# A change to a kernel

A Trainium2 kernel in raw Bass. Each change is traced through the code before it is run; then its result is given, and at the end why.

## The inputs

From the reference program:

~~~python
D_MODEL = 1024
BATCH = 1
SEQ = 256
DEPTH = 1
EPS = 1e-6
ROPE_THETA = 500000.0
Q_BLOCK = 128
MLA_HEADS = 8
MLA_Q_LORA = 256
MLA_KV_LORA = 128
MLA_NOPE = 64
MLA_ROPE = 32
MLA_V = 64
DSA_HEADS = 8
DSA_HEAD_DIM = 64
DSA_ROT = DSA_HEAD_DIM // 4
IDX_HEADS = 8
IDX_DIM = 64
IDX_ROT = IDX_DIM // 4
TOPK_MAX = 256
N_EXPERTS = 32
TOP_K = 4
D_FF = 1024
SWIGLU_LIMIT = 7.0
SWIGLU_ALPHA = 1.702
EXPERT_BLOCK = 256
IN_SPLITS = (MLA_Q_LORA, MLA_KV_LORA, MLA_ROPE,
             DSA_HEADS * DSA_HEAD_DIM, DSA_HEAD_DIM, DSA_HEAD_DIM,
             IDX_HEADS * IDX_DIM, IDX_DIM, IDX_HEADS,
             D_MODEL, D_MODEL)
D_IN = 256 + 128 + 32 + 512 + 64 + 64 + 512 + 64 + 8 + D_MODEL + D_MODEL
kernel_name = 'hybrid_mla_dsa_gated_moe_block'
_drawn_inputs = setup_inputs
def setup_inputs(seed: int = 0) -> dict:
    key = jax.random.key(seed)
    ks = jax.random.split(key, 20)
    f32 = jnp.float32
    L = DEPTH
    def nrm(k, shape, scale):
        return jax.random.normal(k, shape, f32) * scale
    def gain(k, shape):
        return 1.0 + 0.1 * jax.random.normal(k, shape, f32)
    return {
        'x': nrm(ks[0], (BATCH, SEQ, D_MODEL), 1.0),
        'positions': jnp.tile(jnp.arange(SEQ, dtype=jnp.int32)[None, :], (BATCH, 1)),
        'attn_norm_g': gain(ks[1], (L, D_MODEL)),
        'w_in': nrm(ks[2], (L, D_MODEL, D_IN), D_MODEL ** -0.5),
        'mla_q_norm_g': gain(ks[3], (L, MLA_Q_LORA)),
        'mla_w_uq': nrm(ks[4], (L, MLA_Q_LORA, MLA_HEADS * (MLA_NOPE + MLA_ROPE)), MLA_Q_LORA ** -0.5),
        'mla_kv_norm_g': gain(ks[5], (L, MLA_KV_LORA)),
        'mla_w_ukv': nrm(ks[6], (L, MLA_KV_LORA, MLA_HEADS * (MLA_NOPE + MLA_V)), MLA_KV_LORA ** -0.5),
        'w_branch_mla': nrm(ks[7], (L, MLA_HEADS * MLA_V, D_MODEL), (MLA_HEADS * MLA_V) ** -0.5),
        'w_branch_dsa': nrm(ks[8], (L, DSA_HEADS * DSA_HEAD_DIM, D_MODEL), (DSA_HEADS * DSA_HEAD_DIM) ** -0.5),
        'w_out': nrm(ks[9], (L, D_MODEL, D_MODEL), D_MODEL ** -0.5),
        'ffn_norm_g': gain(ks[10], (L, D_MODEL)),
        'router_w': nrm(ks[11], (L, D_MODEL, N_EXPERTS), D_MODEL ** -0.5),
        'router_b': nrm(ks[12], (L, N_EXPERTS), 0.01),
        'w_gate_up': nrm(ks[13], (L, N_EXPERTS, D_MODEL, 2 * D_FF), D_MODEL ** -0.5),
        'b_gate_up': nrm(ks[14], (L, N_EXPERTS, 2 * D_FF), 0.02),
        'w_down': nrm(ks[15], (L, N_EXPERTS, D_FF, D_MODEL), D_FF ** -0.5),
        'b_down': nrm(ks[16], (L, N_EXPERTS, D_MODEL), 0.02),
        'final_norm_g': gain(ks[17], (D_MODEL,)),
    }
def setup_inputs(seed=0):
    import zlib
    import numpy as np
    out = dict(_drawn_inputs(seed))
    spreads = {}
    factors = {'b_gate_up': 5.161, 'b_down': 5.973}
    for name, (base, spread) in spreads.items():
        noise = np.random.default_rng([zlib.crc32(name.encode()), seed]).standard_normal(out[name].shape)
        drawn = base * np.exp(spread * noise) if base else spread * noise
        out[name] = __import__('jax').numpy.asarray(drawn.astype(out[name].dtype))
    for name, factor in factors.items():
        out[name] = (out[name] * factor).astype(out[name].dtype)
    return out
~~~

## The kernel

This version passes the check below. Parts that the changes do not touch are left out, as marked.

~~~python
from contextlib import ExitStack
import numpy as np
import concourse.bass as bass
from concourse import mybir
ALU = mybir.AluOpType
ACT = mybir.ActivationFunctionType
AXX = mybir.AxisListType.X
F32 = mybir.dt.float32
F32R = mybir.dt.float32r
I32 = mybir.dt.int32
P = 128
TOKENS, D = 256, 1024
TT = TOKENS // P
EPS = 1e-6
# ... lines 15 to 17 left out
HEADS = 8
Q_LORA, KV_LORA, NOPE, ROPE, V_DIM = 256, 128, 64, 32, 64
QK = NOPE + ROPE
HD, ROT = 64, 16
# ... lines 22 to 28 left out
EXPERTS, EXP_K, FF = 32, 4, 1024
LIMIT, ALPHA = 7.0, 1.702
SLOTS = 64
CHUNKS = TOKENS // SLOTS
TABLE = EXPERTS * (CHUNKS + 1)
KC = D // P
BLK = 512
UNIT = KC * BLK
RING = 6
FRONT_UNITS = 13
# ... lines 39 to 41 left out
GU_COLS = [0, FF, BLK, FF + BLK]
Z_UNITS = [[(C_QI, 512)], [(C_KB, 128), (C_KI, HD + HEADS)], [(C_QB, 512)], [(0, C_QB)]]
BATCHES = [(0, (0, 2, 4, 6)), (0, (1, 3, 5, 7)),
           (1, (0, 2)), (1, (1, 3)), (1, (4, 6)), (1, (5, 7))]
CONST = {"ident": P, "ident2": SLOTS, "before": P, "ones": P, "slot": P, "causal": P, "invfreq": ROPE // 2}
# ... lines 47 to 62 left out
def build(nc, x, positions, attn_norm_g, w_in, mla_q_norm_g, mla_w_uq, mla_kv_norm_g, mla_w_ukv,
# ... lines 64 to 67 left out
    with ctx:
        def sb(name, shape, dt=F32, scope=ctx):
            return scope.enter_context(nc.sbuf_tensor(name, shape, dt))
        def sem(name):
            return ctx.enter_context(nc.semaphore(name))
        cst = sb("cst", [P, sum(CONST.values())])
        xs = sb("x_res", [P, TT, D])
        gain = sb("gain", [P, D])
        bias_gu = sb("bias_gu", [P, EXPERTS, 16])
        raw = sb("raw", [P, RING, UNIT])
        stat = sb("stat", [P, 16])
# ... lines 79 to 84 left out
        hT = fb("hT", [P, KC, TOKENS])
        area_k = fb("area_k", [P, HEADS * TOKENS])
        z_qi = area_k[:, 0:4 * TOKENS].rearrange("p (t n) -> p t n", t=TT)
        dsaT = area_k[:, 0:4 * TOKENS].rearrange("p (j t) -> p j t", j=4)
        c_qT = area_k[:, 4 * TOKENS:6 * TOKENS].rearrange("p (c t) -> p c t", c=2)
        c_kvT = area_k[:, 6 * TOKENS:7 * TOKENS]
        diag = area_k[:, 7 * TOKENS:8 * TOKENS].rearrange("p (t n) -> p t n", t=TT)
        kmT = area_k[0:QK, :].rearrange("p (h t) -> p h t", h=HEADS)
        z_kv = fb("z_kv", [P, TT, 200])
        z_qb = fb("z_qb", [P, TT, 512])
        z_ml = fb("z_ml", [P, TT, C_QB])
        sgT = fb("sgT", [P, KC, 2, TOKENS])
        qT = fb("qT", [P, 4, TOKENS])
        kT = fb("kT", [P, TOKENS])
        kk = fb("kk", [P, TT, 2, HD])
# ... lines 100 to 102 left out
        allow = fb("allow", [P, TT, TOKENS])
        area_p = fb("area_p", [P, 4 * BLK])
        prob = area_p[:, 0:2 * BLK].rearrange("p (b n) -> p b n", b=2)
        probT = area_p[:, 2 * BLK:4 * BLK].rearrange("p (b n) -> p b n", b=2)
        k_ml = area_p[:, 0:TT * HEADS * QK].rearrange("p (t h d) -> p t h d", t=TT, h=HEADS)
        q_ml = fb("q_ml", [P, TT, HEADS, QK])
        v_ml = fb("v_ml", [P, TT, HEADS, V_DIM])
        bgu = h2[0:EXPERTS, :, :].rearrange("p t n -> p (t n)")
        qmT = h2[0:QK, :, :].rearrange("p t n -> p (t n)").rearrange("p (h t) -> p h t", h=HEADS)
        rstd_row = fb("rstd_row", [P, TOKENS])
        g_in = fb("g_in", [P, KC])
        g_q = fb("g_q", [P, 2])
        g_kv = fb("g_kv", [P, 1])
        pos_i = fb("pos_i", [P, TT], I32)
# ... lines 117 to 128 left out
        mx = fb("mx", [P, 2, 4])
        den = fb("den", [P, 2, 4])
        rw = fb("rw", [P, KC, EXPERTS])
        rb = fb("rb", [P, EXPERTS])
# ... lines 133 to 138 left out
        mlaT = q_ml_flat[:, 0:4 * TOKENS].rearrange("p (j t) -> p j t", j=4)
# ... lines 140 to 155 left out
        B = [ctx.enter_context(nc.psum_tensor(f"bank{i}", [P, BLK], F32)) for i in range(8)]
        ZB, TB, SB, VB = B[0:2], B[2:4], B[4:6], B[6:8]
        ACC, MM, PREP, GUT = B[0:4], B[4:6], B[6], B[7]
        def const(name, rows=P):
            a = CONST_AT[name]
            return cst[0:rows, a:a + CONST[name]]
# ... lines 162 to 169 stand in the diff
        out_done = sem("out_done")
        act_step = sem("act_step")
        dve_step = sem("dve_step")
        pool_step = sem("pool_step")
        x_sq = sem("x_sq")
        x_ms = sem("x_ms")
        x_rt = sem("x_rt")
        diag_ok = sem("diag_ok")
        xT_ps = sem("xT_ps")
        rstd_ps = sem("rstd_ps")
        hT_ok = sem("hT_ok")
# ... lines 181 to 183 left out
        bgu_ps = sem("bgu_ps")
        bgu_ok = sem("bgu_ok")
        z_ps = sem("z_ps")
        z_ok = sem("z_ok")
        qi_rot = sem("qi_rot")
        qi_ps = sem("qi_ps")
# ... lines 190 to 200 left out
        up_a = sem("up_a")
        up_d = sem("up_d")
        ml_rot = sem("ml_rot")
        qb_rot = sem("qb_rot")
# ... lines 205 to 207 left out
        g_ps = sem("g_ps")
        g_ok = sem("g_ok")
        s_ps = sem("s_ps")
        s_mx = sem("s_mx")
        p_ex = sem("p_ex")
        p_ok = sem("p_ok")
        pT_ps = sem("pT_ps")
        pT_ok = sem("pT_ok")
        pv_ps = sem("pv_ps")
        pv_ok = sem("pv_ok")
        qd_ps = sem("qd_ps")
        qd_ok = sem("qd_ok")
# ... lines 220 to 274 left out
        def unit3(n, cols=BLK):
            return unit(n)[:, 0:KC * cols].rearrange("p (c n) -> p c n", c=KC)
        U_UP, U_G, U_BR, U_WO = 4, 5, 9, 11
# ... lines 278 to 310 left out
            def step(ins):
                n[0] += 1
                ins.then_inc(signal, 1)
                eng.wait_ge(signal, n[0])
            return step
# ... lines 316 to 322 stand in the diff
                done = raw_in[n % RING]
                if n < 4 and n != 1:
                    c0, w = Z_UNITS[n][0]
                    sp.dma_start(unit3(n, w), w_in_v[:, :, c0:c0 + w]).then_inc(done, 16)
                elif n == 1:
                    at = 0
                    for c0, w in Z_UNITS[1]:
                        sp.dma_start(unit3(1, 200)[:, :, at:at + w], w_in_v[:, :, c0:c0 + w]).then_inc(done, 16)
                        at += w
                elif n == U_UP:
                    sp.dma_start(up_kv, w_ukv_v).then_inc(done, 16)
                    sp.dma_start(up_q, w_uq_v).then_inc(done, 16)
                elif n < U_BR:
                    c0 = GATES_AT + (n - U_G) * BLK
                    sp.dma_start(unit3(n), w_in_v[:, :, c0:c0 + BLK]).then_inc(done, 16)
                elif n < U_WO:
                    sp.dma_start(br_w[n - U_BR], w_br_v[n - U_BR]).then_inc(done, 16)
                else:
                    c0 = (n - U_WO) * BLK
                    sp.dma_start(unit3(n), w_out_v[:, :, c0:c0 + BLK]).then_inc(done, 16)
            def load_expert(e, u):
                if u < 4:
                    c0 = GU_COLS[u]
                    to = raw[:, slot_of(u), :].rearrange("p (c n) -> p c n", c=KC)
# ... lines 347 to 353 stand in the diff
                load_expert(0, u)
            sp.wait_ge(n_ok, 1)
            items = sp.value_load(n_items[0:1, 0:1], min_val=EXPERTS, max_val=EXPERTS * CHUNKS)
# ... lines 357 to 361 left out
            for t in range(TT):
                sp.wait_ge(o_ok, t + 1)
                sp.dma_start(out[0, t * P:(t + 1) * P, :], xs[:, t, :]).then_inc(out_done, 16)
            sp.wait_ge(out_done, 16 * TT)
        @block.tensor
        def _(pe):
            def gemm(o, lhs, rhs, n, start=True):
                for c in range(n):
# ... lines 370 to 376 stand in the diff
                    tr = pe.transpose(B[2 + c // 2][:, a:a + P], xs[:, t, c:D:KC], ident)
                tr.then_inc(xT_ps, 1)
            pe.wait_ge(diag_ok, TT)
# ... lines 380 to 394 stand in the diff
                landed_front(pe, n)
# ... lines 396 to 403 stand in the diff
                t, heads = BATCHES[b % 6]
                w = P * (t + 1)
                for m, h in enumerate(heads):
                    mm = pe.matmul(SB[b % 2][:, m * w:(m + 1) * w], q(h, t), k(h, w), start=True, stop=True)
                mm.then_inc(signal, 1)
            def pair_q(h, t):
                return qT[HD * (h % 2):HD * (h % 2) + HD, h // 2, t * P:(t + 1) * P]
            def pair_k(h, w):
                return kT[HD * (h % 2):HD * (h % 2) + HD, 0:w]
            def turn_pairs(zq, signal):
                for j in range(4):
                    for t in range(TT):
                        a = (j % 2) * TOKENS + t * P
                        tr = pe.transpose(TB[j // 2][:, a:a + P], zq[:, t, j * P:(j + 1) * P], ident)
                    if j % 2:
                        tr.then_inc(signal, 1)
                for t in range(TT):
                    tr = pe.transpose(VB[0][:, t * P:(t + 1) * P], kk[:, t, :, :].rearrange("p a d -> p (a d)"), ident)
                tr.then_inc(signal, 1)
            g_n = 0
            def gate_block():
                nonlocal g_n
                n = U_G + g_n // 4
                if g_n % 4 == 0:
# ... lines 428 to 442 stand in the diff
            for b in range(6):
# ... lines 444 to 450 stand in the diff
                                      z_ml[:, t, c:Q_LORA:2], ident)
            tr.then_inc(c_ps, 1)
            for t in range(TT):
# ... lines 454 to 460 stand in the diff
            n = 0
            for t in range(TT):
                at = slice(t * P, (t + 1) * P)
                if t:
                    pe.wait_ge(up_a, 2)
# ... lines 466 to 478 left out
            for j in range(4):
                for src, out_ok in ((q_ml, mq_ok), (k_ml, mk_ok)):
                    if j:
                        pe.wait_ge(out_ok, j)
                    for h in (2 * j, 2 * j + 1):
                        for t in range(TT):
                            a = (h % 2) * TOKENS + t * P
                            tr = pe.transpose(TB[n % 2][0:QK, a:a + P], src[:, t, h, :], ident)
                    tr.then_inc(mT_ps, 1)
# ... lines 488 to 527 stand in the diff
            pe.wait_ge(s_mx, 12)
            for mc in range(KC):
                if mc >= 2:
                    pe.wait_ge(br_ok, 2 * (mc - 1) - 1)
                for i, o in enumerate((mlaT, dsaT)):
                    mm = gemm(SB[mc % 2][:, i * TOKENS:(i + 1) * TOKENS],
# ... lines 534 to 654 left out
            scatter(0, items)
            scatter(1, items)
# ... lines 657 to 676 stand in the diff
            act.wait_ge(x_ms, 1)
            act.activation(stat[:, 4:6], stat[:, 2:4], ACT.Sqrt).then_inc(x_rt, 1)
# ... lines 679 to 689 left out
            for j in range(2):
                act.wait_ge(qi_ps, j + 1)
                act.copy(qT[:, 2 * j:2 * j + 2, :].rearrange("p j t -> p (j t)"), TB[j][:, :]).then_inc(qi_ok, 1)
# ... lines 693 to 703 stand in the diff
                step(act.activation(probT[:, 0, 0:KV_LORA], z_ml[:, t, Q_LORA:Q_LORA + KV_LORA],
                                    ACT.Square, accum_out=stat[:, 9 + t:10 + t]))
# ... lines 706 to 717 stand in the diff
            act.wait_ge(idx_ac, 6)
            for t in range(TT):
                act.wait_ge(up_ps, 2 * t + 1)
                q_flat = q_ml[:, t, :, :].rearrange("p h d -> p (h d)")
                act.activation(q_flat[:, 0:BLK], SB[0][:, :], ACT.Copy, scale=stat[:, 11 + t:12 + t]).then_inc(up_a, 1)
                act.activation(q_flat[:, BLK:768], SB[1][:, 0:256], ACT.Copy, scale=stat[:, 11 + t:12 + t]).then_inc(up_a, 1)
                act.wait_ge(up_ps, 2 * t + 2)
                for j in range(2):
                    src = VB[j][:, :].rearrange("p (h d) -> p h d", h=4)
                    act.activation(k_ml[:, t, 4 * j:4 * j + 4, 0:NOPE], src[:, :, 0:NOPE], ACT.Copy,
                                   scale=stat[:, 13 + t:14 + t]).then_inc(up_a, 1)
            gate_evac()
            gate_evac()
# ... lines 731 to 759 stand in the diff
            act.wait_ge(br_ps, KC)
            act.dma_start(bd, b_down[0]).then_inc(bd_in, 16)
            for t in range(TT):
                act.wait_ge(x1_ok, 2 * t + 2)
                step(act.activation(h2[:, t, :], xs[:, t, :], ACT.Square, accum_out=stat[:, t:t + 1]))
                act.copy(stat[:, 6:7], stat[:, t:t + 1]).then_inc(f_sq, 1)
                act.wait_ge(f_ms, t + 1)
                act.activation(stat[:, 4 + t:5 + t], stat[:, 2 + t:3 + t], ACT.Sqrt).then_inc(f_rt, 1)
            act.wait_ge(h2_ok, TT)
            for j in range(2):
                act.dma_start(gain[:, j * BLK:(j + 1) * BLK],
                              final_norm_g[j * BLK:(j + 1) * BLK].partition_broadcast(P)).then_inc(gain_in, 16)
            for j in range(4):
                act.wait_ge(h2T_ps, j + 1)
                t, a = j // 2, (j % 2) * 4
                act.copy(h2T[:, a:a + 4, t * P:(t + 1) * P], B[4 + j][:, :].rearrange("p (c t) -> p c t", c=4)).then_inc(h2T_ok, 1)
            act.wait_ge(lg_mx, 1)
            for t in range(TT):
                ex = act.activation(r_b[:, t, :], lg[:, t, :], ACT.Exp, bias=r_s[:, t, 0:1])
            ex.then_inc(lg_ex, 1)
# ... lines 780 to 845 left out
        def _(dve):
            step = stepper(dve, dve_step)
            def rotate(view, heads, half, every, temps, step, eng):
                ta, tb = (x[:, :, 0:heads, 0:2 * half] for x in temps)
                shape = [P, TT, heads, half]
                cos = trig[:, 0, :, 0:16:every].unsqueeze(2).to_broadcast(shape)
                sin = trig[:, 1, :, 0:16:every].unsqueeze(2).to_broadcast(shape)
                neg = nsin[:, :, 0:16:every].unsqueeze(2).to_broadcast(shape)
                x1, x2 = view[:, :, :, 0:half], view[:, :, :, half:2 * half]
                eng.tensor_tensor(ta[:, :, :, 0:half], x1, cos, ALU.mult)
                eng.tensor_tensor(ta[:, :, :, half:2 * half], x2, cos, ALU.mult)
# ... lines 857 to 864 stand in the diff
                last = dve.tensor_scalar(ang[:, 0, t, :], const("invfreq"), pos_f[:, t:t + 1], None, ALU.mult)
            step(last)
# ... lines 867 to 872 left out
            for _ in range(3):
                part = float((np.float32(rest).view(np.uint32) & np.uint32(0xFFFFF000)).view(np.float32))
                rest -= part
# ... lines 876 to 896 stand in the diff
            dve.wait_ge(z_ok, 2)
            step(rotate(z_qi[:, :, :].rearrange("p t (h d) -> p t h d", h=HEADS)[:, :, :, 0:ROT], HEADS, ROT // 2, 2, (ropa, ropb), step, dve))
            dve.wait_ge(z_ok, 4)
# ... lines 900 to 905 stand in the diff
                dve.wait_ge(idx_rl, b + 1)
                for m, h in enumerate(heads):
                    src = prob[:, b % 2, m * w:(m + 1) * w]
# ... lines 909 to 918 left out
                last = dve.tensor_tensor(score[:, t, t * P:(t + 1) * P], score[:, t, t * P:(t + 1) * P], const("causal"), ALU.add)
            step(last)
            def topk():
                for t in range(TT):
                    w = P * (t + 1)
                    sc, wk = score[:, t, 0:w], work[:, t, 0:w]
                    for r in range(TOPK // 8):
                        step(dve.max(top8[:, t, :], sc if r == 0 else wk))
                        if r < TOPK // 8 - 1:
                            step(dve.match_replace(wk, top8[:, t, :], sc if r == 0 else wk, REMOVED))
                        if r % 3 == 2:
                            yield
                    over, same, count = (pick[:, j, 0:w] for j in range(3))
                    thr = top8[:, t, 7:8]
                    dve.tensor_scalar(over, sc, thr, 0.0, ALU.is_gt, ALU.add, accum_out=cnt[:, t:t + 1])
                    step(dve.tensor_scalar(same, sc, thr, None, ALU.is_equal))
                    dve.tensor_tensor_scan(count, same, same, 0.0, ALU.add, ALU.max)
                    step(dve.tensor_scalar(cnt[:, t:t + 1], cnt[:, t:t + 1], -1.0, float(TOPK), ALU.mult, ALU.add))
                    step(dve.scalar_tensor_tensor(out=same, in0=count, scalar=cnt[:, t:t + 1], in1=same, op0=ALU.is_le, op1=ALU.mult))
                    step(dve.tensor_tensor(over, over, same, ALU.add))
                    step(dve.tensor_scalar(allow[:, t, 0:w], over, -1.0, -NEG, ALU.add, ALU.mult))
                    step(dve.tensor_tensor(allow[:, t, t * P:(t + 1) * P], allow[:, t, t * P:(t + 1) * P], const("causal"), ALU.add))
                    yield
# ... lines 942 to 944 left out
            for c in range(2):
                dve.wait_ge(c_ps, 1)
                last = dve.tensor_scalar(c_qT[:, c, :], TB[0][:, c * TOKENS:(c + 1) * TOKENS], g_q[:, c:c + 1], None, ALU.mult)
            last.then_inc(c_ok, 1)
            dve.wait_ge(c_ps, 2)
            dve.tensor_scalar(c_kvT[:, :], TB[1][:, 0:TOKENS], g_kv[:, 0:1], None, ALU.mult).then_inc(c_ok, 1)
# ... lines 951 to 956 stand in the diff
                for j in range(2):
                    src = VB[j][:, :].rearrange("p (h d) -> p h d", h=4)
                    dve.tensor_scalar(v_ml[:, t, 4 * j:4 * j + 4, :], src[:, :, NOPE:NOPE + V_DIM],
                                      stat[:, 13 + t:14 + t], None, ALU.mult).then_inc(up_d, 1)
# ... lines 961 to 996 stand in the diff
                sg = sgT[:, mc, :, :].rearrange("p a t -> p (a t)")
                dve.tensor_tensor(sg, sg, SB[mc % 2][:, :], ALU.mult).then_inc(br_ok, 1)
                dve.wait_ge(br_ok, 2 * mc + 1)
                dve.tensor_tensor(mT[:, mc, :], sg[:, 0:TOKENS], sg[:, TOKENS:2 * TOKENS], ALU.add).then_inc(br_ok, 1)
            for t in range(TT):
                for n in range(2):
# ... lines 1003 to 1008 stand in the diff
                step(dve.reciprocal(stat[:, t:t + 1], stat[:, 4 + t:5 + t]))
                dve.scalar_tensor_tensor(out=h2[:, t, :], in0=xs[:, t, :], scalar=stat[:, t:t + 1], in1=gain[:, :],
# ... lines 1011 to 1015 left out
            for t in range(TT):
                last = dve.tensor_scalar(r_s[:, t, 0:1], top8[:, t, 0:1], -1.0, None, ALU.mult)
# ... lines 1018 to 1103 left out
                low_act(1)
                low(11)
                split_x(i + 2)
# ... lines 1107 to 1113 stand in the diff
                    at = slice(n * BLK, (n + 1) * BLK)
                    dve.tensor_tensor(xs[:, t, at], xs[:, t, at], ACC[2 * t + n][:, :], ALU.add).then_inc(y_ok, 1)
                dve.wait_ge(y_sq, t + 1)
                dve.tensor_scalar(stat[:, 2 + t:3 + t], stat[:, t:t + 1], 1.0 / D, EPS, ALU.mult, ALU.add).then_inc(y_ms, 1)
# ... lines 1118 to 1123 left out
        def _(pool):
            step = stepper(pool, pool_step)
            def rotate(view, heads, half, every):
                ta, tb = (x[:, :, 0:heads, 0:2 * half] for x in (ropc, ropd))
                shape = [P, TT, heads, half]
                cos = trig[:, 0, :, 0:16:every].unsqueeze(2).to_broadcast(shape)
                sin = trig[:, 1, :, 0:16:every].unsqueeze(2).to_broadcast(shape)
                neg = nsin[:, :, 0:16:every].unsqueeze(2).to_broadcast(shape)
                x1, x2 = view[:, :, :, 0:half], view[:, :, :, half:2 * half]
                pool.tensor_tensor(ta[:, :, :, 0:half], x1, cos, ALU.mult)
                pool.tensor_tensor(ta[:, :, :, half:2 * half], x2, cos, ALU.mult)
                pool.tensor_tensor(tb[:, :, :, 0:half], x2, neg, ALU.mult)
# ... lines 1136 to 1141 stand in the diff
            step(rotate(z_ml[:, :, Q_LORA + KV_LORA:C_QB].unsqueeze(2), 1, ROPE // 2, 1))
            for t in range(TT):
                last = pool.tensor_copy(k_ml[:, t, :, NOPE:QK],
                                        z_ml[:, t, Q_LORA + KV_LORA:C_QB].unsqueeze(1).to_broadcast([P, HEADS, ROPE]))
# ... lines 1146 to 1158 stand in the diff
                for half in range(2):
                    pool.wait_ge(prod_ok, 2 * i + (half + 1))
                    pool.wait_ge(sig2_ok, 2 * i + (half + 1))
# ... lines 1162 to 1178 left out
~~~

## The check

Each version is built for the chip and then run in the instruction-level simulator with its race detector on. The run must end, and the outputs must be finite and agree with the reference within bounds. A version can fail by a data race, a semaphore race, a deadlock, NaN or inf, wrong values, a read of memory that it has not written, or a refusal by the build. The simulator fills memory that was never written with NaN and refuses most reads of bytes that still belong to an earlier tile. The race detector takes semaphore waits and drains, with what follows from them, as order. Queue order serves between TensorE's matmuls and transposes, except in the row-tile case below; on another engine it does not order a compute instruction's write after an earlier compute instruction's read, whatever the distance. It also counts as data races, when nothing orders them, two engines on one PSUM bank and 32-partition quadrant, reads included; two matmuls from different row tiles of one tiling mode into one bank and quadrant; and two Pool instructions in which different Q7 cores both read or both write the same 16 partitions, the cores being counted from each operand's start partition. A wait on an engine's compute instruction covers its earlier compute instructions. Most reads of SBUF or PSUM bytes last written under another tensor's name are refused, padding included.

## Change 1, to the kernel above

~~~diff
--- before.py
+++ after.py
@@ -162,8 +162,9 @@
         ident = const("ident")
         x_in = sem("x_in")
         cst_in = sem("cst_in")
+        early_in = sem("early_in")
         small_in = sem("small_in")
-        SMALL = 16 * 10
+        SMALL = 16 * 5
         bd_in = sem("bd_in")
         gain_in = sem("gain_in")
         raw_in = [sem(f"raw_in{i}") for i in range(RING)]
@@ -316,7 +317,13 @@
         block = ctx.enter_context(nc.Block())
         @block.sync
         def _(sp):
-            sp.dma_start(xs[:, :, :], x[0].rearrange("(t p) d -> p t d", p=P)).then_inc(x_in, 16)
+            for t in range(TT):
+                sp.dma_start(xs[:, t, :], x[0, t * P:(t + 1) * P, :]).then_inc(x_in, 16)
+            sp.dma_start(cst[:, :], consts).then_inc(cst_in, 16)
+            sp.dma_start(g_in[:, :], attn_norm_g[0].rearrange("(p c) -> p c", c=KC)).then_inc(early_in, 16)
+            for t in range(TT):
+                sp.dma_start(pos_i[:, t:t + 1], positions[0, t * P:(t + 1) * P].rearrange("(p a) -> p a", a=1))\
+                    .then_inc(early_in, 16)
             def load_front(n):
                 if n >= RING:
                     used_up(sp, n - RING)
@@ -347,7 +354,19 @@
                     sp.dma_start(to, w_gu_v[e, :, :, c0:c0 + BLK]).then_inc(raw_in[slot_of(u)], 16)
                 else:
                     sp.dma_start(raw[:, slot_of(u), :], w_dn_v[e, u - 4]).then_inc(raw_in[slot_of(u)], 16)
-            for n in range(FRONT_UNITS):
+            load_front(0)
+            load_front(1)
+            sp.dma_start(bgu, b_gate_up[0]).then_inc(small_in, 16)
+            sp.dma_start(g_q[:, :], mla_q_norm_g[0].rearrange("(p c) -> p c", c=2)).then_inc(small_in, 16)
+            sp.dma_start(g_kv[:, :], mla_kv_norm_g[0].rearrange("(p c) -> p c", c=1)).then_inc(small_in, 16)
+            sp.dma_start(rw[:, :, :], router_w[0].rearrange("(p c) n -> p c n", c=KC)).then_inc(small_in, 16)
+            sp.dma_start(rb[:, :], router_b[0].partition_broadcast(P)).then_inc(small_in, 16)
+            load_front(2)
+            load_front(3)
+            for j in range(2):
+                sp.dma_start(gain[:, j * BLK:(j + 1) * BLK],
+                             ffn_norm_g[0, j * BLK:(j + 1) * BLK].partition_broadcast(P)).then_inc(gain_in, 16)
+            for n in range(4, FRONT_UNITS):
                 load_front(n)
             for u in range(UNITS):
                 used_up(sp, FRONT_UNITS + u - RING)
@@ -370,7 +389,7 @@
                     mm = pe.matmul(o, lhs(c), rhs(c), start=start and c == 0, stop=c == n - 1)
                 return mm
             pe.wait_ge(cst_in, 16)
-            pe.wait_ge(x_in, 16)
+            pe.wait_ge(x_in, 16 * TT)
             for c in range(KC):
                 for t in range(TT):
                     a = (c % 2) * TOKENS + t * P
@@ -380,15 +399,7 @@
             for t in range(TT):
                 mm = pe.matmul(B[6][:, t * P:(t + 1) * P], const("ones"), diag[:, t, :], start=True, stop=True)
             mm.then_inc(rstd_ps, 1)
-            pe.wait_ge(small_in, SMALL)
-            for u in range(4):
-                for c in range(4):
-                    a = GU_COLS[u] + c
-                    j = (u * 4 + c) * EXPERTS
-                    tr = pe.transpose(B[7][:, j:j + EXPERTS], bgu[:, a:GU_COLS[u] + BLK:4], ident[0:EXPERTS, 0:EXPERTS])
-            tr.then_inc(bgu_ps, 1)
             z_n = 0
-            pe.wait_ge(hT_ok, KC)
             def z_unit(n):
                 nonlocal z_n
                 w = sum(c for _, c in Z_UNITS[n])
@@ -396,8 +407,11 @@
                 for t in range(TT):
                     if z_n >= 2:
                         pe.wait_ge(z_ok, z_n - 1)
-                    mm = gemm(ZB[t][:, 0:w], lambda c: hT[:, c, t * P:(t + 1) * P],
-                              lambda c: unit3(n, w)[:, c, :], KC)
+                    for c in range(KC):
+                        if z_n == 0:
+                            pe.wait_ge(hT_ok, c + 1)
+                        mm = pe.matmul(ZB[t][:, 0:w], hT[:, c, t * P:(t + 1) * P], unit3(n, w)[:, c, :],
+                                       start=c == 0, stop=c == KC - 1)
                     mm.then_inc(z_ps, 1)
                     z_n += 1
             def scores(b, q, k, signal):
@@ -428,15 +442,23 @@
                     landed_front(pe, n)
                 if g_n >= 2:
                     pe.wait_ge(g_ok, g_n - 1)
+                else:
+                    pe.wait_ge(z_ok, 7 + g_n)
                 a = (g_n % 4) * P
                 mm = gemm(ZB[g_n % 2][:, 0:TOKENS], lambda c: unit3(n)[:, c, a:a + P], lambda c: hT[:, c, :], KC)
                 mm.then_inc(g_ps, 1)
                 g_n += 1
             z_unit(0)
             z_unit(1)
+            pe.wait_ge(small_in, SMALL)
+            for u in range(4):
+                for c in range(4):
+                    a = GU_COLS[u] + c
+                    j = (u * 4 + c) * EXPERTS
+                    tr = pe.transpose(B[7][:, j:j + EXPERTS], bgu[:, a:GU_COLS[u] + BLK:4], ident[0:EXPERTS, 0:EXPERTS])
+            tr.then_inc(bgu_ps, 1)
             z_unit(2)
             pe.wait_ge(qi_rot, 1)
-            pe.wait_ge(hT_ok, KC + 1)
             turn_pairs(z_qi, qi_ps)
             z_unit(3)
             pe.wait_ge(qi_ok, 3)
@@ -444,7 +466,13 @@
                 if b >= 2:
                     pe.wait_ge(idx_rl, b - 1)
                 scores(b, pair_q, pair_k, idx_ps)
+                if b in (1, 3):
+                    gate_block()
+            pe.wait_ge(qb_rot, 1)
+            turn_pairs(z_qb, qd_ps)
+            gate_block()
             pe.wait_ge(z_ok, 8)
+            pe.wait_ge(qd_ok, 3)
             for c in range(2):
                 for t in range(TT):
                     tr = pe.transpose(TB[0][:, c * TOKENS + t * P:c * TOKENS + (t + 1) * P],
@@ -454,7 +482,7 @@
                 tr = pe.transpose(TB[1][:, t * P:(t + 1) * P], z_ml[:, t, Q_LORA:Q_LORA + KV_LORA], ident)
             tr.then_inc(c_ps, 1)
             gate_block()
-            gate_block()
+            pe.wait_ge(bgu_ok, 1)
             landed_front(pe, U_UP)
             pe.wait_ge(c_ok, 2)
             pe.wait_ge(idx_rl, 6)
@@ -488,40 +516,45 @@
                     n += 1
             pe.wait_ge(mq_ok, 4)
             pe.wait_ge(mk_ok, 4)
-            def attend(first, q, k, v):
-                for b in range(first, first + 6):
-                    if b >= 2:
-                        pe.wait_ge(s_mx, b - 1)
-                    scores(b, q, k, s_ps)
+            def scores_of(b):
+                if b >= 2:
+                    pe.wait_ge(s_mx, b - 1)
+                if b < 6:
+                    scores(b, lambda h, t: qmT[:, h, t * P:(t + 1) * P], lambda h, w: kmT[:, h, 0:w], s_ps)
+                else:
+                    scores(b, pair_q, pair_k, s_ps)
+            def turn_probs(b):
+                pe.wait_ge(p_ok, b + 1)
+                if b >= 2:
+                    pe.wait_ge(pT_ok, b - 1)
+                for m in range(4):
+                    tr = pe.transpose(TB[b % 2][:, m * P:(m + 1) * P], prob[:, b % 2, m * P:(m + 1) * P], ident)
+                tr.then_inc(pT_ps, 1)
+            def values(b):
+                t, heads = BATCHES[b % 6]
+                pe.wait_ge(pT_ok, b + 1)
+                if b in (6, 8):
+                    pe.wait_ge(pv_ok, t + 1)
+                for m in range(4):
+                    h = heads[m // (t + 1)]
+                    kt = m % (t + 1)
+                    half = V_DIM * (h % 2)
+                    v = v_ml[:, kt, h, :] if b < 6 else z_kv[:, kt, HD:2 * HD]
+                    mm = pe.matmul(VB[t][half:half + V_DIM, (h // 2) * P:(h // 2 + 1) * P], v,
+                                   probT[:, b % 2, m * P:(m + 1) * P], start=kt == 0, stop=kt == t)
+                mm.then_inc(pv_ps, 1)
+            pe.wait_ge(up_d, 4)
+            pe.wait_ge(up_a, 8)
+            scores_of(0)
+            for b in range(12):
+                if b < 11:
+                    scores_of(b + 1)
+                if b:
+                    values(b - 1)
+                if g_n < 16:
                     gate_block()
-                    t, heads = BATCHES[b % 6]
-                    pe.wait_ge(p_ok, b + 1)
-                    if b >= 2:
-                        pe.wait_ge(pT_ok, b - 1)
-                    for m in range(4):
-                        tr = pe.transpose(TB[b % 2][:, m * P:(m + 1) * P], prob[:, b % 2, m * P:(m + 1) * P], ident)
-                    tr.then_inc(pT_ps, 1)
-                    pe.wait_ge(pT_ok, b + 1)
-                    if b == first and first:
-                        pe.wait_ge(pv_ok, 2)
-                    if b % 6 == 0:
-                        pe.wait_ge(up_d, 4)
-                        pe.wait_ge(up_a, 8)
-                    for m in range(4):
-                        h = heads[m // (t + 1)]
-                        kt = m % (t + 1)
-                        half = V_DIM * (h % 2)
-                        mm = pe.matmul(VB[t][half:half + V_DIM, (h // 2) * P:(h // 2 + 1) * P], v(h, kt),
-                                       probT[:, b % 2, m * P:(m + 1) * P], start=kt == 0, stop=kt == t)
-                    mm.then_inc(pv_ps, 1)
-            attend(0, lambda h, t: qmT[:, h, t * P:(t + 1) * P], lambda h, w: kmT[:, h, 0:w],
-                   lambda h, kt: v_ml[:, kt, h, :])
-            pe.wait_ge(qb_rot, 1)
-            pe.wait_ge(pT_ok, 6)
-            pe.wait_ge(pv_ok, 2)
-            turn_pairs(z_qb, qd_ps)
-            pe.wait_ge(qd_ok, 3)
-            attend(6, pair_q, pair_k, lambda h, kt: z_kv[:, kt, HD:2 * HD])
+                turn_probs(b)
+            values(11)
             landed_front(pe, U_BR)
             landed_front(pe, U_BR + 1)
             pe.wait_ge(pv_ok, 4)
@@ -657,20 +690,8 @@
         @block.scalar
         def _(act):
             step = stepper(act, act_step)
-            act.dma_start(cst[:, :], consts).then_inc(cst_in, 16)
-            for t in range(TT):
-                act.dma_start(pos_i[:, t:t + 1], positions[0, t * P:(t + 1) * P].rearrange("(p a) -> p a", a=1))\
-                    .then_inc(small_in, 16)
-            act.dma_start(g_in[:, :], attn_norm_g[0].rearrange("(p c) -> p c", c=KC)).then_inc(small_in, 16)
-            act.dma_start(g_q[:, :], mla_q_norm_g[0].rearrange("(p c) -> p c", c=2)).then_inc(small_in, 16)
-            act.dma_start(g_kv[:, :], mla_kv_norm_g[0].rearrange("(p c) -> p c", c=1)).then_inc(small_in, 16)
-            act.dma_start(rw[:, :, :], router_w[0].rearrange("(p c) n -> p c n", c=KC)).then_inc(small_in, 16)
-            act.dma_start(rb[:, :], router_b[0].partition_broadcast(P)).then_inc(small_in, 16)
-            act.dma_start(bgu, b_gate_up[0]).then_inc(small_in, 16)
-            act.dma_start(gain[:, 0:BLK], ffn_norm_g[0, 0:BLK].partition_broadcast(P)).then_inc(small_in, 16)
-            act.dma_start(gain[:, BLK:D], ffn_norm_g[0, BLK:D].partition_broadcast(P)).then_inc(small_in, 16)
-            act.wait_ge(x_in, 16)
-            for t in range(TT):
+            for t in range(TT):
+                act.wait_ge(x_in, 16 * (t + 1))
                 step(act.activation(sgT[:, 0:2, :, :].rearrange("p c a t -> p (c a t)"),
                                     xs[:, t, :], ACT.Square, accum_out=stat[:, t:t + 1]))
             act.copy(stat[:, 6:7], stat[:, 1:2]).then_inc(x_sq, 1)
@@ -693,11 +714,24 @@
             act.wait_ge(qi_ps, 3)
             act.copy(kT[:, :], VB[0][:, 0:TOKENS]).then_inc(qi_ok, 1)
             z_evac(3)
+            g_n = 0
+            def gate_evac():
+                nonlocal g_n
+                act.wait_ge(g_ps, g_n + 1)
+                act.copy(sgT[:, g_n % KC, g_n // KC, :], ZB[g_n % 2][:, 0:TOKENS]).then_inc(g_ok, 1)
+                g_n += 1
             for b in range(6):
                 act.wait_ge(idx_ps, b + 1)
                 if b >= 2:
                     act.wait_ge(idx_ac, b - 1)
                 act.activation(prob[:, b % 2, :], SB[b % 2][:, :], ACT.Relu, scale=HD ** -0.5).then_inc(idx_rl, 1)
+                if b in (1, 3):
+                    gate_evac()
+            for j in range(2):
+                act.wait_ge(qd_ps, j + 1)
+                act.copy(qT[:, 2 * j:2 * j + 2, :].rearrange("p j t -> p (j t)"), TB[j][:, :]).then_inc(qd_ok, 1)
+            act.wait_ge(qd_ps, 3)
+            act.copy(kT[:, :], VB[0][:, 0:TOKENS]).then_inc(qd_ok, 1)
             for t in range(TT):
                 step(act.activation(probT[:, 0, 0:Q_LORA], z_ml[:, t, 0:Q_LORA],
                                     ACT.Square, accum_out=stat[:, 7 + t:8 + t]))
@@ -706,12 +740,6 @@
             act.copy(stat[:, 6:7], stat[:, 10:11]).then_inc(c_sq, 1)
             act.wait_ge(c_ms, 1)
             act.activation(stat[:, 7:11], stat[:, 7:11], ACT.Sqrt).then_inc(c_rt, 1)
-            g_n = 0
-            def gate_evac():
-                nonlocal g_n
-                act.wait_ge(g_ps, g_n + 1)
-                act.copy(sgT[:, g_n % KC, g_n // KC, :], ZB[g_n % 2][:, 0:TOKENS]).then_inc(g_ok, 1)
-                g_n += 1
             gate_evac()
             gate_evac()
             act.wait_ge(c_rs, 1)
@@ -731,29 +759,31 @@
             for j in range(4):
                 act.wait_ge(mT_ps, 2 * j + 1)
                 act.copy(qmT[:, 2 * j:2 * j + 2, :].rearrange("p h t -> p (h t)"), TB[0][0:QK, :]).then_inc(mq_ok, 1)
-            def attend(first):
-                for b in range(first, first + 6):
-                    t, heads = BATCHES[b % 6]
-                    w = P * (t + 1)
-                    act.wait_ge(s_mx, b + 1)
-                    for m in range(len(heads)):
-                        ex = act.activation(prob[:, b % 2, m * w:(m + 1) * w], prob[:, b % 2, m * w:(m + 1) * w], ACT.Exp,
-                                            bias=mx[:, b % 2, m:m + 1], accum_out=den[:, b % 2, m:m + 1])
-                    ex.then_inc(p_ex, 1)
+            def exps(b):
+                t, heads = BATCHES[b % 6]
+                w = P * (t + 1)
+                act.wait_ge(s_mx, b + 1)
+                for m in range(len(heads)):
+                    ex = act.activation(prob[:, b % 2, m * w:(m + 1) * w], prob[:, b % 2, m * w:(m + 1) * w], ACT.Exp,
+                                        bias=mx[:, b % 2, m:m + 1], accum_out=den[:, b % 2, m:m + 1])
+                ex.then_inc(p_ex, 1)
+            def out_of(b):
+                if b % 6 in (1, 5):
+                    act.wait_ge(pv_ps, b + 1)
+                    t = BATCHES[b % 6][0]
+                    to = mlaT if b < 6 else dsaT
+                    act.copy(to[:, :, t * P:(t + 1) * P], VB[t][:, :].rearrange("p (j q) -> p j q", j=4)).then_inc(pv_ok, 1)
+            exps(0)
+            for b in range(12):
+                if b < 11:
+                    exps(b + 1)
+                if b:
+                    out_of(b - 1)
+                if g_n < 16:
                     gate_evac()
-                    act.wait_ge(pT_ps, b + 1)
-                    act.copy(probT[:, b % 2, :], TB[b % 2][:, :]).then_inc(pT_ok, 1)
-                    if b % 6 in (1, 5):
-                        act.wait_ge(pv_ps, b + 1)
-                        to = mlaT if first == 0 else dsaT
-                        act.copy(to[:, :, t * P:(t + 1) * P], VB[t][:, :].rearrange("p (j q) -> p j q", j=4)).then_inc(pv_ok, 1)
-            attend(0)
-            for j in range(2):
-                act.wait_ge(qd_ps, j + 1)
-                act.copy(qT[:, 2 * j:2 * j + 2, :].rearrange("p j t -> p (j t)"), TB[j][:, :]).then_inc(qd_ok, 1)
-            act.wait_ge(qd_ps, 3)
-            act.copy(kT[:, :], VB[0][:, 0:TOKENS]).then_inc(qd_ok, 1)
-            attend(6)
+                act.wait_ge(pT_ps, b + 1)
+                act.copy(probT[:, b % 2, :], TB[b % 2][:, :]).then_inc(pT_ok, 1)
+            out_of(11)
             act.wait_ge(g_ok, 16)
             for mc in range(0, KC, 2):
                 act.activation(sgT[:, mc:mc + 2, :, :], sgT[:, mc:mc + 2, :, :], ACT.Sigmoid).then_inc(sig_ok, 1)
@@ -857,8 +887,22 @@
                 eng.tensor_tensor(tb[:, :, :, 0:half], x2, neg, ALU.mult)
                 step(eng.tensor_tensor(tb[:, :, :, half:2 * half], x1, sin, ALU.mult))
                 return eng.tensor_tensor(view, ta, tb, ALU.add)
-            dve.wait_ge(small_in, SMALL)
+            dve.wait_ge(x_sq, 1)
+            dve.tensor_scalar(stat[:, 2:4], stat[:, 0:2], 1.0 / D, EPS, ALU.mult, ALU.add).then_inc(x_ms, 1)
+            dve.wait_ge(x_rt, 1)
+            step(dve.reciprocal(stat[:, 0:2], stat[:, 4:6]))
             dve.wait_ge(cst_in, 16)
+            for t in range(TT):
+                dve.tensor_scalar(diag[:, t, :], ident, stat[:, t:t + 1], None, ALU.mult).then_inc(diag_ok, 1)
+            dve.wait_ge(rstd_ps, 1)
+            dve.wait_ge(early_in, 48)
+            step(dve.tensor_copy(rstd_row[:, :], B[6][:, 0:TOKENS]))
+            for c in range(KC):
+                dve.wait_ge(xT_ps, c + 1)
+                a = (c % 2) * TOKENS
+                dve.scalar_tensor_tensor(out=hT[:, c, :], in0=B[2 + c // 2][:, a:a + TOKENS], scalar=g_in[:, c:c + 1],
+                                         in1=rstd_row[:, :], op0=ALU.mult, op1=ALU.mult).then_inc(hT_ok, 1)
+            dve.wait_ge(early_in, 48)
             step(dve.tensor_copy(pos_f[:, :], pos_i[:, :]))
             for t in range(TT):
                 dve.tensor_scalar(ang[:, 1, t, :], const("invfreq"), pos_f[:, t:t + 1], None, ALU.mult)
@@ -876,21 +920,6 @@
                 step(dve.scalar_tensor_tensor(out=ang[:], in0=turns[:], scalar=-part, in1=ang[:], op0=ALU.mult, op1=ALU.add))
             step(dve.tensor_scalar(ang[:, 0], ang[:, 0], float(np.pi / 2), None, ALU.add))
             dve.tensor_scalar(ang[:], ang[:], 3.1415925, -3.1415925, ALU.min, ALU.max).then_inc(ang_ok, 1)
-            dve.wait_ge(x_sq, 1)
-            dve.tensor_scalar(stat[:, 2:4], stat[:, 0:2], 1.0 / D, EPS, ALU.mult, ALU.add).then_inc(x_ms, 1)
-            dve.wait_ge(x_rt, 1)
-            step(dve.reciprocal(stat[:, 0:2], stat[:, 4:6]))
-            for t in range(TT):
-                dve.tensor_scalar(diag[:, t, :], ident, stat[:, t:t + 1], None, ALU.mult).then_inc(diag_ok, 1)
-            dve.wait_ge(rstd_ps, 1)
-            step(dve.tensor_copy(rstd_row[:, :], B[6][:, 0:TOKENS]))
-            for c in range(KC):
-                dve.wait_ge(xT_ps, c + 1)
-                a = (c % 2) * TOKENS
-                dve.scalar_tensor_tensor(out=hT[:, c, :], in0=B[2 + c // 2][:, a:a + TOKENS], scalar=g_in[:, c:c + 1],
-                                         in1=rstd_row[:, :], op0=ALU.mult, op1=ALU.mult).then_inc(hT_ok, 1)
-            dve.wait_ge(bgu_ps, 1)
-            dve.tensor_copy(bias_gu[:, :, :], B[7][:, :].rearrange("p (j e) -> p e j", e=EXPERTS)).then_inc(hT_ok, 1)
             dve.wait_ge(trig_ok, 1)
             dve.tensor_scalar(nsin[:, :, :], trig[:, 1], -1.0, None, ALU.mult).then_inc(nsin_ok, 1)
             dve.wait_ge(nsin_ok, 1)
@@ -900,6 +929,8 @@
             step(rotate(z_kv[:, :, 2 * HD:3 * HD].unsqueeze(2)[:, :, :, 0:ROT], 1, ROT // 2, 2, (ropa, ropb), step, dve))
             step(dve.tensor_scalar(w_idx[:, :, :], z_kv[:, :, 3 * HD:3 * HD + HEADS], HEADS ** -0.5, None, ALU.mult))
             dve.tensor_copy(kk[:, :, :, :], z_kv[:, :, 2 * HD:3 * HD].unsqueeze(2).to_broadcast([P, TT, 2, HD])).then_inc(qi_rot, 1)
+            dve.wait_ge(bgu_ps, 1)
+            dve.tensor_copy(bias_gu[:, :, :], B[7][:, :].rearrange("p (j e) -> p e j", e=EXPERTS)).then_inc(bgu_ok, 1)
             for b in range(6):
                 t, heads = BATCHES[b]
                 w = P * (t + 1)
@@ -951,6 +982,9 @@
             dve.wait_ge(c_rt, 1)
             dve.reciprocal(stat[:, 11:15], stat[:, 7:11]).then_inc(c_rs, 1)
             dve.wait_ge(c_rs, 1)
+            parts = topk()
+            for _ in range(3):
+                next(parts)
             for t in range(TT):
                 dve.wait_ge(up_ps, 2 * t + 2)
                 dve.wait_ge(up_a, 4 * t + 4)
@@ -961,36 +995,42 @@
             for j in range(4):
                 dve.wait_ge(mT_ps, 2 * j + 2)
                 dve.tensor_copy(kmT[:, 2 * j:2 * j + 2, :].rearrange("p h t -> p (h t)"), TB[1][0:QK, :]).then_inc(mk_ok, 1)
-            parts = topk()
-            def attend(first, scale):
-                for b in range(first, first + 6):
-                    t, heads = BATCHES[b % 6]
-                    w, n = P * (t + 1), len(heads)
-                    src = SB[b % 2][:, :].rearrange("p (h k) -> p h k", h=n)
-                    pr = prob[:, b % 2, :].rearrange("p (h k) -> p h k", h=n)
-                    dve.wait_ge(s_ps, b + 1)
-                    if b >= 2:
-                        dve.wait_ge(pT_ps, b - 1)
-                    if first:
-                        mask = allow[:, t, 0:w].unsqueeze(1).to_broadcast([P, n, w])
-                        step(dve.scalar_tensor_tensor(out=pr, in0=src, scalar=scale, in1=mask, op0=ALU.mult, op1=ALU.add))
-                    else:
-                        if t:
-                            dve.tensor_scalar(pr[:, :, 0:P], src[:, :, 0:P], scale, None, ALU.mult)
-                        mask = const("causal").unsqueeze(1).to_broadcast([P, n, P])
-                        step(dve.scalar_tensor_tensor(out=pr[:, :, t * P:w], in0=src[:, :, t * P:w], scalar=scale, in1=mask,
-                                                      op0=ALU.mult, op1=ALU.add))
-                    step(dve.tensor_reduce(mx[:, b % 2, 0:n], pr, AXX, ALU.max))
-                    dve.tensor_scalar(mx[:, b % 2, 0:n], mx[:, b % 2, 0:n], -1.0, None, ALU.mult).then_inc(s_mx, 1)
-                    if not first:
-                        next(parts, None)
-                    dve.wait_ge(p_ex, b + 1)
-                    step(dve.reciprocal(den[:, b % 2, 0:n], den[:, b % 2, 0:n]))
-                    dve.tensor_tensor(pr, pr, den[:, b % 2, 0:n].unsqueeze(2).to_broadcast([P, n, w]), ALU.mult).then_inc(p_ok, 1)
-            attend(0, QK ** -0.5)
-            for _ in parts:
-                pass
-            attend(6, HD ** -0.5)
+            def masked(b):
+                t, heads = BATCHES[b % 6]
+                w, n = P * (t + 1), len(heads)
+                scale = (QK if b < 6 else HD) ** -0.5
+                src = SB[b % 2][:, :].rearrange("p (h k) -> p h k", h=n)
+                pr = prob[:, b % 2, :].rearrange("p (h k) -> p h k", h=n)
+                dve.wait_ge(s_ps, b + 1)
+                if b >= 2:
+                    dve.wait_ge(pT_ps, b - 1)
+                if b >= 6:
+                    mask = allow[:, t, 0:w].unsqueeze(1).to_broadcast([P, n, w])
+                    step(dve.scalar_tensor_tensor(out=pr, in0=src, scalar=scale, in1=mask, op0=ALU.mult, op1=ALU.add))
+                else:
+                    if t:
+                        dve.tensor_scalar(pr[:, :, 0:P], src[:, :, 0:P], scale, None, ALU.mult)
+                    mask = const("causal").unsqueeze(1).to_broadcast([P, n, P])
+                    step(dve.scalar_tensor_tensor(out=pr[:, :, t * P:w], in0=src[:, :, t * P:w], scalar=scale, in1=mask,
+                                                  op0=ALU.mult, op1=ALU.add))
+                step(dve.tensor_reduce(mx[:, b % 2, 0:n], pr, AXX, ALU.max))
+                dve.tensor_scalar(mx[:, b % 2, 0:n], mx[:, b % 2, 0:n], -1.0, None, ALU.mult).then_inc(s_mx, 1)
+            def normalised(b):
+                t, heads = BATCHES[b % 6]
+                w, n = P * (t + 1), len(heads)
+                pr = prob[:, b % 2, :].rearrange("p (h k) -> p h k", h=n)
+                dve.wait_ge(p_ex, b + 1)
+                step(dve.reciprocal(den[:, b % 2, 0:n], den[:, b % 2, 0:n]))
+                dve.tensor_tensor(pr, pr, den[:, b % 2, 0:n].unsqueeze(2).to_broadcast([P, n, w]), ALU.mult).then_inc(p_ok, 1)
+            masked(0)
+            for b in range(12):
+                if b == 5:
+                    for _ in parts:
+                        pass
+                if b < 11:
+                    masked(b + 1)
+                normalised(b)
+                next(parts, None)
             for mc in range(KC):
                 dve.wait_ge(br_ps, mc + 1)
                 dve.wait_ge(sig_ok, mc // 2 + 1)
@@ -1003,6 +1043,7 @@
                     dve.wait_ge(wo_ps, 2 * t + n + 1)
                     at = slice(n * BLK, (n + 1) * BLK)
                     dve.tensor_tensor(xs[:, t, at], xs[:, t, at], B[2 * t + n][:, :], ALU.add).then_inc(x1_ok, 1)
+                dve.wait_ge(gain_in, 32)
                 dve.wait_ge(f_sq, t + 1)
                 dve.tensor_scalar(stat[:, 2 + t:3 + t], stat[:, t:t + 1], 1.0 / D, EPS, ALU.mult, ALU.add).then_inc(f_ms, 1)
                 dve.wait_ge(f_rt, t + 1)
@@ -1107,7 +1148,7 @@
             item(0)
             with dve.Fori(1, items) as i:
                 item(i)
-            dve.wait_ge(gain_in, 32)
+            dve.wait_ge(gain_in, 64)
             dve.wait_ge(ev_used, UNITS * items + 2)
             for t in range(TT):
                 for n in range(2):
@@ -1136,6 +1177,13 @@
                 step(pool.tensor_tensor(tb[:, :, :, half:2 * half], x1, sin, ALU.mult))
                 return pool.tensor_tensor(view, ta, tb, ALU.add)
             pool.wait_ge(nsin_ok, 1)
+            pool.wait_ge(z_ok, 6)
+            step(rotate(z_qb[:, :, :].rearrange("p t (h d) -> p t h d", h=HEADS)[:, :, :, 0:ROT], HEADS, ROT // 2, 2))
+            step(rotate(z_kv[:, :, 0:HD].unsqueeze(2)[:, :, :, 0:ROT], 1, ROT // 2, 2))
+            pool.wait_ge(qi_ps, 3)
+            for t in range(TT):
+                last = pool.tensor_copy(kk[:, t, :, :], z_kv[:, t, 0:HD].unsqueeze(1).to_broadcast([P, 2, HD]))
+            last.then_inc(qb_rot, 1)
             pool.wait_ge(z_ok, 8)
             pool.wait_ge(c_sq, 1)
             pool.wait_ge(idx_ac, 6)
@@ -1146,13 +1194,6 @@
             step(last)
             pool.wait_ge(up_a, 8)
             rotate(q_ml[:, :, :, NOPE:QK], HEADS, ROPE // 2, 1).then_inc(ml_rot, 1)
-            pool.wait_ge(ml_rot, 1)
-            step(rotate(z_qb[:, :, :].rearrange("p t (h d) -> p t h d", h=HEADS)[:, :, :, 0:ROT], HEADS, ROT // 2, 2))
-            step(rotate(z_kv[:, :, 0:HD].unsqueeze(2)[:, :, :, 0:ROT], 1, ROT // 2, 2))
-            pool.wait_ge(qi_ps, 3)
-            for t in range(TT):
-                last = pool.tensor_copy(kk[:, t, :, :], z_kv[:, t, 0:HD].unsqueeze(1).to_broadcast([P, 2, HD]))
-            last.then_inc(qb_rot, 1)
             pool.wait_ge(n_ok, 1)
             items = pool.value_load(n_items[0:1, 0:1], min_val=EXPERTS, max_val=EXPERTS * CHUNKS)
             with pool.Fori(0, items) as i:
~~~

### Trace

1. Hunks in order.
 - Semaphores: `early_in` is new, and `SMALL` falls from 160 to 80.
 - SP: x is split into two DMAs on `x_in`. `cst`, `g_in` and `pos_i` move to SP. The small loads follow units 0 and 1, and `gain` goes to `gain_in`.
 - PE: waits `x_in` 32. The bias transposes (B[7]) move behind z_unit(1). z_unit(0) waits `hT_ok` per chunk. `gate_block` waits `z_ok`. Gates and `turn_pairs(z_qb)` move earlier, and attention is pipelined over 12 batches.
 - ACT: its opening DMAs are removed, and it waits `x_in` 16*(t+1). `gate_evac`, the qd copies and the exps are reordered.
 - DVE: the norm precedes the angles. `bgu_ok`, topk, `masked`/`normalised` and the `gain_in` waits of 32 and 64 change.
 - Pool: the z_qb rotation moves ahead of the MLA rotation.

2. Small loads. `small_in` gets bgu, g_q, g_kv, rw and rb: five DMAs, 80 = `SMALL`. `early_in` gets g_in and two pos_i: 48, and both DVE waits ask for 48. These are full totals, so no partial count is used. `cst_in` has one DMA and is waited at 16.

3. `x_in`. SP issues `sp.dma_start(xs[:, t, :], x[0, t * P:(t + 1) * P, :]).then_inc(x_in, 16)` for t = 0 and t = 1, with no wait between. Both transfers are therefore in flight on one semaphore that will reach 32. PE waits 32, which is the full total. ACT waits `act.wait_ge(x_in, 16 * (t + 1))`: 16 at t=0, then 32 at t=1. After the first wait it reads `xs[:, 0, :]` in the Square.

4. Can 16 be reached without the first DMA complete? The Trainium skill's DMA page states that each participating engine posts its own +1, that completion is not FIFO per issuing engine, and that with two DMAs in flight on one semaphore the later one's early increments can fill the count of the earlier. Each tile half spans 128 partitions, so k = 16. For example, 15 engines of DMA 0 and one engine of DMA 1 make 16 while one engine's eight partitions of `xs[:, 0, :]` are outstanding. Taken as whole increments, DMA 1's 16 also meets the wait.
 Does another wait on ACT cover it? The removed block had only ACT's own DMA starts and `act.wait_ge(x_in, 16)`, which was then the full count of a single DMA. Nothing printed in front of the new wait on ACT orders the two. The suspicion stands: the wait can be met by different increments, and the read behind it is unordered with DMA 0's write.

5. `gain_in`. SP gives 32, and DVE waits 32 before using `gain`. ACT's later two DMAs come after `act.wait_ge(h2_ok, TT)`, and h2 is produced behind DVE's wait of 32. The last wait is 64, the full total. The later DMAs cannot fill the first wait, so this closes.

6. `hT_ok` and B[7]. In z_unit(0), t=0 waits 1 to 8; `z_n` is still 0 throughout its inner loop. t=1 follows with all eight chunks ready. The ninth increment became `bgu_ok`, which PE waits on before the up-projection can use VB[1] = B[7]. The `rstd_row` read of B[6] precedes `hT_ok` on DVE through a step, so `turn_pairs` into VB[0] is ordered after it.

7. Gates. g_n=0 waits `z_ok` 7 and g_n=1 waits 8, which covers the last reads of ZB[0] and ZB[1]. ACT evacuates after idx batches 1 and 3, two more before `c_rs`, two after the up copies, then ten in the loop: 16. PE prints 2+1+1 before the up stage and runs `if g_n < 16` in the loop. The up stage's own calls stand in omitted lines; the old printed total of 2+12 implies two there, giving 6 and then 10. The counts match.

8. Early `turn_pairs(z_qb)`. PE waits `qi_ok` 3 before the scores, so TB and VB[0] are free. Pool writes kk only after `qi_ps` 3. ACT overwrites qT and kT after `qd_ps`, which lies behind all six index score batches on PE. `qd_ok` 3 precedes PE's next use of TB and of VB. Pool's z_kv columns 0:64 do not meet DVE's 128:192. This closes.

9. Attention, b=0: scores 0 and 1, then turn 0 waits `p_ok` 1. DVE runs masked 0, masked 1, normalised 0. ACT runs exps 0, exps 1, then copies probT 0. `masked(1)` needs only `s_ps` 2, so there is no cycle.
 Middle, b=6: scores 7 needs `s_mx` 6, values 5 needs `pT_ok` 6, turn 6 needs `p_ok` 7. masked 7 waits `pT_ps` 6, so prob[1] is free. ACT's copy into probT[0] follows `pT_ps` 7, behind values 4 on PE. out_of(5) runs in this trip; values(6), in trip 7, waits `pv_ok` 1, and values(8) waits 2.
 Last: values 11 waits `pT_ok` 12, and out_of(11) waits `pv_ps` 12.
 `allow` is complete because `for _ in parts` runs at b=5 before masked(6). dsaT overlays kmT, but its first write waits `pv_ps` 8, behind every kmT read on PE.

10. Topk's earlier start writes `work`, `pick` and `top8`; their layout is in omitted lines, so no finding rests there.

11. Weighing. The pipelining, banks and gate counts close. The ACT wait of 16 on `x_in`, shared by two unordered DMAs, does not; it is also the first wait of the kernel that matters. It leads to a possible race on `xs[:, 0, :]`, but the primary defect is the ambiguous semaphore count. The forecast is a semaphore race. The doubt is whether the detector treats two DMAs of one issuing queue as ordered; the Trainium skill says they are not.

Verdict before the run: it fails with a semaphore race (chance of passing: 14 in 100).

### Result

The version failed with a semaphore race.

~~~text
SemaphoreRace: Activation (I-1345) waits for semaphore $100 x_in >= 16, which can be met by SP (I-52) (incremented it to 16) and also by SP (I-53) (incremented it to 32): on hardware the wait may pass after either.
~~~

## Trying a fix

Step 4 found this: Activation I-1345 is the wait for `x_in` >= 16, SP I-52 and I-53 the two unordered x loads. Each load needs its own semaphore, which keeps ACT's early start; waiting 32 would lose it. Other printed counts are full totals or ordered.

~~~diff
--- before.py
+++ after.py
@@ -161,5 +161,5 @@
             return cst[0:rows, a:a + CONST[name]]
         ident = const("ident")
-        x_in = sem("x_in")
+        x_in = [sem(f"x_in{t}") for t in range(TT)]
         cst_in = sem("cst_in")
         early_in = sem("early_in")
@@ -319,5 +319,5 @@
         def _(sp):
             for t in range(TT):
-                sp.dma_start(xs[:, t, :], x[0, t * P:(t + 1) * P, :]).then_inc(x_in, 16)
+                sp.dma_start(xs[:, t, :], x[0, t * P:(t + 1) * P, :]).then_inc(x_in[t], 16)
             sp.dma_start(cst[:, :], consts).then_inc(cst_in, 16)
             sp.dma_start(g_in[:, :], attn_norm_g[0].rearrange("(p c) -> p c", c=KC)).then_inc(early_in, 16)
@@ -390,5 +390,6 @@
                 return mm
             pe.wait_ge(cst_in, 16)
-            pe.wait_ge(x_in, 16 * TT)
+            for t in range(TT):
+                pe.wait_ge(x_in[t], 16)
             for c in range(KC):
                 for t in range(TT):
@@ -692,5 +693,5 @@
             step = stepper(act, act_step)
             for t in range(TT):
-                act.wait_ge(x_in, 16 * (t + 1))
+                act.wait_ge(x_in[t], 16)
                 step(act.activation(sgT[:, 0:2, :, :].rearrange("p c a t -> p (c a t)"),
                                     xs[:, t, :], ACT.Square, accum_out=stat[:, t:t + 1]))
~~~

Each semaphore now has one DMA and is waited at its full 16, so only the load of `xs[:, t, :]` can meet the wait in front of its Square. PE waits for both tiles. One semaphore is added, and a left-out use of `x_in` would break the build. The larger risk is a second fault that the first one hid, such as an overlay of topk's buffers in omitted lines. Chance of passing: 75 in 100.

The patched version passed the check.

The run confirms the repair: `x_in[0]` and `x_in[1]` each take one DMA, and each wait of 16 asks for its full count. The patched version was not run on a chip. The patch cures the fault and gives up nothing of the change: ACT can still square the first tile before the second has landed. It costs one more semaphore. The forecast's worry about topk's buffers was a guess at left-out lines, and the run reported no fault there.

## Why change 1 failed

The deciding rule is in the message, and the Trainium skill's DMA page states it for the chip: two DMAs in flight on one semaphore can fill each other's count, so a wait for less than their total does not show that the first has landed. The second load's increment is ordered neither after ACT's wait nor after the first load's increment. Before the change one DMA loaded all of `xs`, and 16 was its full count. A chip can be harmed too: the skill page reports stale partitions from this arithmetic, so the sum of squares could use unloaded data. That harm was not run here.

The trace in hindsight. The forecast was right, and by the real cause. Steps 3 and 4 decided it. The result settles the doubt in step 11: the checker does not take one issuing queue as order between the two increments. Step 7 rested partly on left-out lines for the two PE gate calls of the up stage, and step 10 left topk's buffers open for the same reason; the patched version ran to the end with both unchanged and passed. It also kept the `gain_in` waits of 32 and 64, which agrees with step 5: the later increments are ordered after the first wait, so they cannot fill it.

To carry over. When several DMAs share a semaphore, check each wait for less than the total of all that may be in flight. A partial count does not name which transfer has landed, even when one queue issues them. A wait for the full total is sound, as on `early_in` and `small_in`, and so is a smaller one when the increments it does not count are ordered after the wait or after those it counts.
